# A change to a kernel

A Trainium2 kernel in Tile for eight cores. Each change is traced through the code before it is run; then its result is given, and at the end why.

## The inputs

From the reference program:

~~~python
D_MODEL = 1024
BATCH = 1
SEQ = 256
DEPTH = 1
CHUNK = 64
Q_BLOCK = 128
EPS = 1e-6
N_HEADS = 16
N_KV_HEADS = 4
HEAD_DIM = 64
ROPE_DIM = HEAD_DIM // 4
ROPE_THETA = 500000.0
IDX_HEADS = 8
IDX_DIM = 64
TOPK_MAX = 256
SSD_D_INNER = 2 * D_MODEL
SSD_HEAD_DIM = 64
SSD_HEADS = SSD_D_INNER // SSD_HEAD_DIM
SSD_GROUPS = 4
SSD_STATE = 128
SSD_CONV = 4
SSD_XBC = SSD_D_INNER + 2 * SSD_GROUPS * SSD_STATE
N_EXPERT_GROUPS = 4
EXPERTS_PER_GROUP = 8
EXPERT_TOPK = 2
EXPERT_HIDDEN = 256
Q_W = N_HEADS * HEAD_DIM
KV_W = N_KV_HEADS * HEAD_DIM
IQ_W = IDX_HEADS * IDX_DIM
SPLITS = (Q_W, KV_W, KV_W, IQ_W, IDX_DIM, IDX_HEADS, SSD_D_INNER, SSD_XBC, SSD_HEADS, D_MODEL, D_MODEL)
IN_PROJ_W = sum(SPLITS)
kernel_name = "hybrid_dsa_ssd_hiermoe_block"
~~~

The reference program's inputs, by name, type and shape, before any split over the cores:

~~~text
x: bfloat16 [1, 256, 1024]
attn_norm: bfloat16 [1, 1024]
w_in: bfloat16 [1, 1024, 9320]
q_norm: bfloat16 [1, 64]
k_norm: bfloat16 [1, 64]
idx_k_norm: bfloat16 [1, 64]
conv_w: bfloat16 [1, 4, 3072]
conv_b: bfloat16 [1, 3072]
dt_bias: bfloat16 [1, 32]
a_log: bfloat16 [1, 32]
d_skip: bfloat16 [1, 32]
ssd_norm: bfloat16 [1, 2048]
w_attn_branch: bfloat16 [1, 1024, 1024]
w_ssd_branch: bfloat16 [1, 2048, 1024]
w_out: bfloat16 [1, 1024, 1024]
ffn_norm: bfloat16 [1, 1024]
w_route_group: bfloat16 [1, 1024, 4]
b_route_group: bfloat16 [1, 4]
w_route_expert: bfloat16 [1, 1024, 32]
b_route_expert: bfloat16 [1, 32]
w_gate: bfloat16 [1, 4, 8, 1024, 256]
w_up: bfloat16 [1, 4, 8, 1024, 256]
w_down: bfloat16 [1, 4, 8, 256, 1024]
~~~

## The kernel

This version passes the check below. Parts that the changes do not touch are left out, as marked.

~~~python
import numpy as np
import concourse.bass as bass
from concourse import mybir
from concourse.kernels.custom_comms import mesh
F32 = mybir.dt.float32
BF = mybir.dt.bfloat16
ACT = mybir.ActivationFunctionType
ALU = mybir.AluOpType
AX = mybir.AxisListType
G = [list(range(8))]
C8 = ("core_a", "core_b", "hbm")
NEG = -1.0e30
EPS = 1e-6
def input_shard_spec():
    return {
        "w_attn_branch": (None, None, C8),
        "w_ssd_branch": (None, None, C8),
        "w_gate": (None, ("core_a", "core_b"), "hbm", None, None),
        "w_up": (None, ("core_a", "core_b"), "hbm", None, None),
        "w_down": (None, ("core_a", "core_b"), "hbm", None, None),
    }
def _tables():
# ... lines 23 to 36 left out
    ident = np.eye(128)
# ... lines 38 to 58 left out
    adm = np.where((r[None, :] // 64) <= (r[:, None] // 64), 0.0, NEG).astype(np.float32)
    own = np.arange(8)[:, None, None] * 16 + np.arange(2)[None, :, None] * 128 + np.arange(16)[None, None, :]
    own = own.reshape(8, 32)
    cs4 = np.stack([np.tile(cos_[:, own], (1, 1, 4)) for cos_ in (cos2, sin2)], 2)
# ... lines 63 to 70 left out
def kernel(tc, ins, outs):
    nc = tc.nc
    V, S, P, T, Q = nc.vector, nc.scalar, nc.gpsimd, nc.tensor, nc.sync
# ... lines 74 to 85 left out
    with tc.sbuf_pool(name="sb", bufs=1) as sb, tc.sbuf_pool(name="sp_", bufs=12) as sp_, tc.sbuf_pool(name="lp_", bufs=4) as lp_, tc.psum_pool(name="pp", bufs=8) as pp:
        def st(name, shape, dt=F32, tag=None):
            return sb.tile(shape, dt, name=name, tag=tag or name)
        def tm(name, shape, dt=F32):
            n = int(np.prod(shape[1:])) * (4 if dt == F32 else 2)
            assert n <= 2048
            return (lp_ if n > 1024 else sp_).tile(shape, dt, name=name, tag="x")
        def ps(name, dt=F32):
            return pp.tile([128, 512 if dt == F32 else 1024], dt, name=name, tag="b")
# ... lines 95 to 101 left out
        S.dma_start(out=gAb[:], in_=ins["attn_norm"][0].rearrange("(k p) -> p k", p=128))
        S.dma_start(out=tabb[:, 0:128], in_=tabb_d[:, 0:128])
        wi = ins["w_in"][0].rearrange("(k p) n -> p k n", p=128)
        def wload(name, off, n, tag=None):
            w = st(name, [128, 8, n], BF, tag=tag)
            Q.dma_start(out=w[:], in_=wi[:, :, bass.ds(off, n)])
            return w
        gB1 = st("gB1", [128, 3, 64], BF)
        S.dma_start(out=gB1[:, 0, :], in_=ins["idx_k_norm"][:, :].to_broadcast([128, 64]))
# ... lines 111 to 123 left out
        P.dma_start(out=cs4[:].rearrange("p a n -> p (a n)"), in_=cs_d[:, bass.ds(pidp * 512, 512)])
# ... lines 125 to 127 left out
        P.dma_start(out=rw[0:4, 256:512].rearrange("j (a c) -> j a c", a=2), in_=cw[:, 2048:3072].rearrange("j (a c) -> j a c", a=2)[:, :, bass.ds(grpp * 128, 128)])
        P.dma_start(out=rw[4:5, 256:512].rearrange("j (a c) -> j a c", a=2), in_=cb[:, 2048:3072].rearrange("j (a c) -> j a c", a=2)[:, :, bass.ds(grpp * 128, 128)])
        P.dma_start(out=rw[0:4, 0:256], in_=cw[:, bass.ds(pidp * 256, 256)])
        P.dma_start(out=rw[4:5, 0:256], in_=cb[:, bass.ds(pidp * 256, 256)])
        hv = st("hv", [128, 3, 4], BF)
        for j, nm in enumerate(["dt_bias", "a_log", "d_skip"]):
            P.dma_start(out=hv[:, j, :], in_=ins[nm][:, bass.ds(pidp * 4, 4)].to_broadcast([128, 4]))
        adm = st("adm", [32, 256])
        P.dma_start(out=adm[:], in_=adm_d[bass.ds(pidp * 32, 32), :])
        vec = st("vec", [10, 128], BF)
        P.dma_start(out=vec[8:10, :], in_=ins["ssd_norm"][0, bass.ds(pidp * 256, 256)].rearrange("(j p) -> j p", p=128))
        xo = st("xo", [32, 1024], BF, tag="xo")
        P.dma_start(out=xo[:], in_=x.rearrange("(t r) n -> t r n", t=2)[:, bass.ds(pidp * 16, 16), :])
# ... lines 141 to 157 left out
        rb = st("rb", [32, 36], BF)
        Q.dma_start(out=rb[:, 0:4], in_=ins["b_route_group"][:, :].to_broadcast([32, 4]))
        Q.dma_start(out=rb[:, 4:36], in_=ins["b_route_expert"][:, :].to_broadcast([32, 32]))
        wrb = st("wrb", [128, 8, 36], BF)
        Q.dma_start(out=wrb[:, :, 0:4], in_=ins["w_route_group"][0].rearrange("(k p) n -> p k n", p=128))
# ... lines 163 to 173 left out
        o = 0
        def tb(n):
            nonlocal o
            a = tab[:, o:o + n]; o += n
            return a
        ident, perm, c16, s16, u0, sel, mske, msko = [tb(n) for n in (128, 128, 32, 32, 256, 32, 8, 8)]
        tri = u0[:, 0:128]
        identb, neg2 = tabb[:, 0:128], tabb[:, 128:384]
        sel3 = tabb[0:96, 384:896]
        slt = tabb[:, 896:960]
        ones = st("ones", [128, 128])
        V.memset(ones[:], 1.0)
        onesb = st("onesb", [128, 128], BF)
        V.memset(onesb[:], 1.0)
# ... lines 188 to 190 left out
        V.memset(eps[:], EPS)
        def rpow(o_, i_, shape_ap):
            P.tensor_tensor(o_, i_, shape_ap, ALU.pow)
        ET = mybir.EngineType
        def projT(name, lhs):
            p_ = ps(name)
            for k in range(8):
                for hl in range(2):
                    T.matmul(p_[:, 0:256], lhsT=lhs(k), rhs=xhl[:, k, hl, :], start=(k == 0 and hl == 0), stop=(k == 7 and hl == 1))
            return p_
        def projN(p_, t, n, w):
            for k in range(8):
                for hl in range(2):
                    T.matmul(p_[:, 0:n], lhsT=xhl[:, k, hl, t * 128:(t + 1) * 128], rhs=w(k), start=(k == 0 and hl == 0), stop=(k == 7 and hl == 1))
# ... lines 205 to 208 left out
        junk = st("junk", [128, 1024], BF)
        es = st("es", [128, 2])
        ms = st("ms", [128, 2])
        rstd = st("rstd", [128, 2])
        RS = st("RS", [128, 256])
        cc = c16.rearrange("p (t d) -> p t d", t=2)
        sn = s16.rearrange("p (t d) -> p t d", t=2)
        with tc.manual_schedule(engines={ET.PE, ET.Activation, ET.DVE}):
            V.tensor_copy(gA[:], gAb[:])
            for k2 in range(4):
# ... lines 219 to 223 left out
                for kk in range(2):
                    k = 2 * k2 + kk
                    S.activation(xhl[:, k, 0, :], tp[:, kk * 256:(kk + 1) * 256], ACT.Copy, scale=gA[:, k:k + 1])
                for kk in range(2):
                    k = 2 * k2 + kk
# ... lines 229 to 231 left out
            for t in range(2):
                p_ = ps("pi")
                projN(p_, t, 76, lambda k: wA[:, k, 512:588])
                pi.append(p_)
            A1 = st("A1", [128, 2, 76])
            for t in range(2):
                S.activation(junk[:], xt[:, t, :], ACT.Square, accum_out=ss[:, t:t + 1])
                S.activation(A1[:, t, :], pi[t][:, 0:76], ACT.Copy)
            V.tensor_scalar(ms[:], ss[:], 1.0 / 1024, EPS, op0=ALU.mult, op1=ALU.add)
            V.tensor_scalar(es[:], ms[:], EPS, None, op0=ALU.mult)
            S.activation(rstd[:], ms[:], ACT.Ln)
            S.activation(rstd[:], rstd[:], ACT.Exp, scale=-0.5)
            iqp = ps("iqp")
            for j in range(4):
# ... lines 246 to 250 left out
            for t in range(2):
                T.matmul(iwp[:, 0:8], lhsT=cs4[:, 2 + t, :], rhs=A1[:, t, 64:72], start=t == 0, stop=t == 1)
            ik = A1[:, :, 0:64]
            sq1_ = tm("sq1_", [128, 2, 64])
            hs1 = st("hs1", [128, 2])
            V.tensor_tensor(sq1_[:], ik, ik, ALU.mult)
            V.reduce_sum(hs1[:], sq1_[:], axis=AX.X)
            V.scalar_tensor_tensor(hs1[:], hs1[:], 1.0 / 64, es[:], op0=ALU.mult, op1=ALU.add)
            S.activation(hs1[:], hs1[:], ACT.Ln)
            S.activation(hs1[:], hs1[:], ACT.Exp, scale=-0.5)
            S.activation(iqs[:], iqp[:, 0:128], ACT.Copy)
            gBi = st("gBi", [128, 64])
            V.tensor_copy(gBi[:], gB1[:, 0, :])
            for t in range(2):
                V.scalar_tensor_tensor(A1[:, t, 0:64], A1[:, t, 0:64], hs1[:, t:t + 1], gBi[:], op0=ALU.mult, op1=ALU.mult)
            r1_ = st("ri1", [128, 2, 16])
            r2_ = st("ri2", [128, 2, 16])
            V.tensor_tensor(r1_[:], A1[:, :, 0:16], cc, ALU.mult)
            for j in range(2):
                V.tensor_tensor(r2_[:, :, j * 8:j * 8 + 8], A1[:, :, 8 - j * 8:16 - j * 8], sn[:, :, j * 8:j * 8 + 8], ALU.mult)
            V.tensor_tensor(A1[:, :, 0:16], r1_[:], r2_[:], ALU.add)
            iqpp = ps("iqpp")
            T.matmul(iqpp[:, 0:128], lhsT=perm, rhs=iqs[:], start=True, stop=True)
            iqt1 = tm("iqt1", [128, 128])
            rsp = ps("rsp")
            for t in range(2):
                dg = tm(f"dg{t}", [128, 128])
                V.tensor_scalar(dg[:], ident, rstd[:, t:t + 1], None, op0=ALU.mult)
                T.matmul(rsp[:, t * 128:(t + 1) * 128], lhsT=ones[:], rhs=dg[:], start=True, stop=True)
            V.tensor_tensor(iqt1[:], iqs[:], cs4[:, 0, :], ALU.mult)
            iqt2 = tm("iqt2", [128, 128])
            V.tensor_tensor(iqt2[:], iqpp[:, 0:128], cs4[:, 1, :], ALU.mult)
            iqT = st("iqT", [128, 128])
            V.tensor_tensor(iqT[:], iqt1[:], iqt2[:], ALU.add)
            S.activation(RS[:], rsp[:, 0:256], ACT.Copy)
            pB = projT("xp", lambda k: w_B[:, k, :])
            ikT = st("ikT", [128, 256])
            tq = ps("tq")
            for t in range(2):
                for b in range(2):
                    T.matmul(tq[b * 64:(b + 1) * 64, t * 128:(t + 1) * 128], lhsT=A1[:, t, 0:64], rhs=ident, start=True, stop=True)
            S.activation(ikT[:], tq[:, 0:256], ACT.Copy)
            vp2 = ps("vp2", BF)
            for i in range(4):
                T.transpose(vp2[:, 16 * i:16 * i + 5], rw[:, i * 128:(i + 1) * 128], identb[0:5, 0:5])
            vvc = st("vvc", [128, 4, 5])
            iws = st("iws", [128, 2])
            iwj = st("iwj", [128, 8])
            wdg = st("wdg", [128, 2, 32])
            for a, mk in enumerate((mske, msko)):
                V.scalar_tensor_tensor(iwj[:], iwp[:, 0:8], 1.0, mk, op0=ALU.mult, op1=ALU.mult, accum_out=iws[:, a:a + 1])
            for a in range(2):
                V.tensor_scalar(wdg[:, a, :], sel, iws[:, a:a + 1], None, op0=ALU.mult)
            hvf = st("hvf", [128, 3, 4])
            V.tensor_copy(hvf[:], hv[:])
            dtb = st("dtb", [128, 2, 4])
            for t in range(2):
                V.scalar_tensor_tensor(dtb[:, t, :], A1[:, t, 72:76], rstd[:, t:t + 1], hvf[:, 0, :], op0=ALU.mult, op1=ALU.add)
            dab = st("dab", [128, 2, 4])
            V.tensor_scalar(dab[:], dtb[:], -1.0, None, op0=ALU.mult)
            V.tensor_tensor(dab[:], dab[:], dtb[:], ALU.min)
            rel = st("rel", [128, 2, 256], tag="rel")
            for a in range(2):
                sp = ps("sp")
                T.matmul(sp[:, 0:256], lhsT=iqT[a * 64:(a + 1) * 64, :], rhs=ikT[a * 64:(a + 1) * 64, :], start=True, stop=True)
                S.activation(rel[:, a, :], sp[:, 0:256], ACT.Relu)
            S.activation(dab[:], dab[:], ACT.Exp)
            S.activation(dab[:], dab[:], ACT.Ln, bias=1.0)
            Aab = st("Aab", [128, 4])
            S.activation(Aab[:], hvf[:, 1, :], ACT.Exp)
            S.preload_act_table_set("exp_and_others")
            V.tensor_copy(vvc[:], vp2[:, 0:64].rearrange("p (i j) -> p i j", i=4)[:, :, 0:5])
            xc = st("xc", [128, 4, 260], tag="xc")
            P.memset(xc[:, :, 0:3], 0.0)
            sc = st("sc", [128, 4, 256], tag="xt")
            acc = {}
            def cv0(i, p_):
                if p_ is None:
                    V.tensor_tensor(xc[:, i, 3:259], xc[:, i, 3:259], RS[:], ALU.mult)
                else:
                    V.tensor_tensor(xc[:, i, 3:259], p_[:, 0:256], RS[:], ALU.mult)
                acc[i] = tm(f"acc{i}", [128, 256])
                S.activation(acc[i][:], xc[:, i, 0:256], ACT.Identity, scale=vvc[:, i, 0:1], bias=vvc[:, i, 4:5])
            def cvj(i, j):
                V.scalar_tensor_tensor(acc[i][:], xc[:, i, j:j + 256], vvc[:, i, j:j + 1], acc[i][:], op0=ALU.mult, op1=ALU.add)
            def cvt(i):
                th = tm(f"th{i}", [128, 256])
                S.activation(th[:], acc[i][:], ACT.Tanh, scale=0.5)
                return th
            def cvs(i, th):
                V.scalar_tensor_tensor(sc[:, i, :], th[:], 1.0, acc[i][:], op0=ALU.add, op1=ALU.mult)
            dtv = st("dtv", [128, 2, 4])
            dtA = st("dtA", [128, 2, 4])
            dth = st("dth", [128, 2, 4])
            cv0(2, pB)
            pC = ps("xp")
            def cproj(ks):
                for k in ks:
                    for hl in range(2):
                        T.matmul(pC[:, 0:256], lhsT=w_C[:, k, :], rhs=xhl[:, k, hl, :], start=(k == 0 and hl == 0), stop=(k == 7 and hl == 1))
            cproj(range(4))
            scp = ps("scp")
            for a in range(2):
                T.matmul(scp[0:32, 0:256], lhsT=wdg[:, a, :], rhs=rel[:, a, :], start=a == 0, stop=a == 1)
            cproj(range(4, 8))
            cvj(2, 1)
            cvj(2, 2)
            cvj(2, 3)
            V.scalar_tensor_tensor(dtv[:], dtb[:], 0.0, dab[:], op0=ALU.max, op1=ALU.add)
            V.scalar_tensor_tensor(dtA[:], dtv[:], -1.0, Aab[:].unsqueeze(1).to_broadcast([128, 2, 4]), op0=ALU.mult, op1=ALU.mult)
            V.tensor_scalar(dth[:], dtv[:], 0.5, None, op0=ALU.mult)
            th2 = cvt(2)
            wk = st("wk", [32, 256])
            V.tensor_tensor(wk[:], scp[0:32, 0:256], adm[:], ALU.add)
            pq = []
            for t in range(2):
                p_ = ps("pq")
                projN(p_, t, 256, lambda k: wA[:, k, 588:844])
                pq.append(p_)
            acp = ps("acp")
            T.matmul(acp[:, 0:4], lhsT=tri, rhs=dtA[:, 0, :], start=True, stop=True)
            T.matmul(acp[:, 4:8], lhsT=ones[:], rhs=dtA[:, 0, :], start=True, stop=False)
            T.matmul(acp[:, 4:8], lhsT=tri, rhs=dtA[:, 1, :], start=False, stop=True)
            att = ps("att")
            T.matmul(att[0:4, 0:256], lhsT=dtA[:, 0, :], rhs=u0, start=True, stop=False)
            T.matmul(att[0:4, 128:256], lhsT=dtA[:, 1, :], rhs=tri, start=False, stop=True)
            a3 = st("a3", [96, 256], BF)
            P.memset(a3[:], 0.0)
            ar = st("ar", [4, 256])
            px = [projT("xp", lambda k: w_x[:, k, i * 128:(i + 1) * 128]) for i in range(2)]
            m8 = st("m8", [32, 8])
            nac = st("nac", [128, 2, 4])
            def rnd(n=1):
                for _ in range(n):
                    V.max(m8[:], wk[:])
                    V.match_replace(wk[:], m8[:], wk[:], -3.0e38)
            V.max(m8[:], wk[:])
            cvs(2, th2)
            V.match_replace(wk[:], m8[:], wk[:], -3.0e38)
            rnd()
            V.tensor_scalar(nac[:].rearrange("p a h -> p (a h)"), acp[:, 0:8], -1.0, None, op0=ALU.mult)
            S.activation(ar[:], att[0:4, 0:256], ACT.Copy)
            V.max(m8[:], wk[:])
            cv0(3, pC)
            V.match_replace(wk[:], m8[:], wk[:], -3.0e38)
            V.max(m8[:], wk[:])
            V.match_replace(wk[:], m8[:], wk[:], -3.0e38)
            cvj(3, 1)
            V.max(m8[:], wk[:])
            cvj(3, 2)
            V.match_replace(wk[:], m8[:], wk[:], -3.0e38)
            cvj(3, 3)
            th3 = cvt(3)
            rnd()
            cvs(3, th3)
            rnd()
            A = st("A", [128, 2, 3, 64], tag="A")
            VP = st("VP", [128, 2, 2, 128])
            P.memset(VP[:], 0.0)
            for t in range(2):
                S.activation(A[:, t].rearrange("p h d -> p (h d)"), pq[t][:, 0:192], ACT.Copy)
            for t in range(2):
                for hh in range(2):
                    S.activation(VP[:, t, hh, hh * 64:hh * 64 + 64], pq[t][:, 192:256], ACT.Copy, scale=rstd[:, t:t + 1])
            for i in range(2):
                S.activation(xc[:, i, 3:259], px[i][:, 0:256], ACT.Copy)
            rnd()
            mb = st("mb", [32, 256], BF)
            V.tensor_scalar(mb[:], wk[:], -1.0e38, NEG, op0=ALU.is_gt, op1=ALU.mult)
            MB = st("MB", [128, 2, 256], BF)
            mesh.tile_mesh_allgather_device(tc, MB[:], mb[:], "R (t p) k -> S (R p) t k", sizes={"t": 2}, replica_groups=G, stream="a")
            P.tensor_copy(a3[0:4, :], ar[:])
            P.tensor_tensor(ar[:], ar[:], a3[0:4, :], ALU.subtract)
            ah = st("ah", [4, 256], BF)
            P.tensor_copy(ah[:], ar[:])
            P.tensor_copy(a3[32:36, :], ah[:])
            P.tensor_tensor(ar[:], ar[:], ah[:], ALU.subtract)
            P.tensor_copy(a3[64:68, :], ar[:])
            gB = st("gB", [128, 3, 64])
            P.tensor_scalar(gB[:, 0:2, :], gB1[:, 1, :].unsqueeze(1).to_broadcast([128, 2, 64]), 0.125, None, op0=ALU.mult)
            P.tensor_copy(gB[:, 2, :], gB1[:, 2, :])
            sq = tm("sq", [128, 2, 3, 64])
            P.tensor_tensor(sq[:], A[:], A[:], ALU.mult)
            hr = st("hr", [128, 2, 3])
            V.reduce_sum(hr[:], sq[:], axis=AX.X)
            V.scalar_tensor_tensor(hr[:], hr[:], 1.0 / 64, es[:].unsqueeze(2).to_broadcast([128, 2, 3]), op0=ALU.mult, op1=ALU.add)
            ths = []
            for i in range(2):
                cv0(i, None)
                for j in range(1, 4):
                    cvj(i, j)
                ths.append(cvt(i))
            for i in range(2):
                cvs(i, ths[i])
        rpow(hr[:], hr[:], mhalf[:, 0:6].rearrange("p (a b) -> p a b", a=2))
        P.tensor_tensor(A[:], A[:], hr[:].unsqueeze(3).to_broadcast([128, 2, 3, 64]), ALU.mult)
        P.tensor_tensor(A[:], A[:], gB[:].unsqueeze(1).to_broadcast([128, 2, 3, 64]), ALU.mult)
        q1_ = st("rq1", [128, 2, 3, 16])
        q2_ = st("rq2", [128, 2, 3, 16])
        P.tensor_tensor(q1_[:], A[:, :, :, 0:16], cc.unsqueeze(2).to_broadcast([128, 2, 3, 16]), ALU.mult)
        for j in range(2):
            P.tensor_tensor(q2_[:, :, :, j * 8:j * 8 + 8], A[:, :, :, 8 - j * 8:16 - j * 8], sn[:, :, j * 8:j * 8 + 8].unsqueeze(2).to_broadcast([128, 2, 3, 8]), ALU.mult)
        P.tensor_tensor(A[:, :, :, 0:16], q1_[:], q2_[:], ALU.add)
        with tc.manual_schedule(engines={ET.PE}):
            vp3 = ps("vp3", BF)
            T.transpose(vp3[:, 0:10], vec[:], identb[0:10, 0:10])
            vv = st("vv", [128, 10])
            V.tensor_copy(vv[:], vp3[:, 0:10])
            gF, gS = vv[:, 0:8], vv[:, 8:10]
            xoT = st("xoT", [128, 8, 32])
            op_ = ps("op_", BF)
            for k in range(8):
                T.transpose(op_[:, k * 32:(k + 1) * 32], xo[:, k * 128:(k + 1) * 128], identb[0:32, 0:32])
            S.activation(xoT[:].rearrange("p k q -> p (k q)"), op_[:, 0:256], ACT.Copy)
            zs = st("zs", [128, 2, 256], tag="junk")
            for i in range(2):
                zp = projT("zp", lambda k: w_z[:, k, i * 128:(i + 1) * 128])
                zz = tm(f"zz{i}", [128, 256])
                S.activation(zz[:], zp[:, 0:256], ACT.Copy)
                P.tensor_tensor(zz[:], zz[:], RS[:], ALU.mult)
                zt = tm(f"zt{i}", [128, 256])
                S.activation(zt[:], zz[:], ACT.Tanh, scale=0.5)
                V.scalar_tensor_tensor(zs[:, i, :], zt[:], 1.0, zz[:], op0=ALU.add, op1=ALU.mult)
            hT = st("hT", [64, 3, 256])
            for h in range(3):
                tq2 = ps("tq2")
                for t in range(2):
                    T.transpose(tq2[0:64, t * 128:(t + 1) * 128], A[:, t, h, :], ident)
                S.activation(hT[:, h, :], tq2[0:64, 0:256], ACT.Copy)
            yap = ps("yap")
            nm_ = st("nm_", [128, 2, 2]); sm_ = st("sm_", [128, 2, 2]); rc_ = st("rc_", [128, 2, 2])
            lps, pes = [], []
            for t in range(2):
                n = 128 * (t + 1)
                lp = ps("lp")
                T.matmul(lp[:, 0:2 * n], lhsT=identb, rhs=MB[:, t, 0:n].unsqueeze(1).to_broadcast([128, 2, n]), start=True, stop=False)
                for h in range(2):
                    T.matmul(lp[:, h * n:(h + 1) * n], lhsT=hT[:, h, t * 128:(t + 1) * 128], rhs=hT[:, 2, 0:n], start=False, stop=h == 1)
                lps.append(lp)
            for t in range(2):
                n = 128 * (t + 1)
                lv = lps[t][:, 0:2 * n].rearrange("p (h n) -> p h n", h=2)
                V.reduce_max(nm_[:, t, :], lv, axis=AX.X)
                V.tensor_scalar(nm_[:, t, :], nm_[:, t, :], -1.0, None, op0=ALU.mult)
                pe = tm(f"pe{t}", [128, 2, n])
                for h in range(2):
                    S.activation(pe[:, h, :], lv[:, h, :], ACT.Exp, bias=nm_[:, t, h:h + 1], accum_out=sm_[:, t, h:h + 1])
                V.reciprocal(rc_[:, t, :], sm_[:, t, :])
                for h in range(2):
                    V.tensor_scalar(pe[:, h, :], pe[:, h, :], rc_[:, t, h:h + 1], None, op0=ALU.mult)
# ... lines 501 to 505 left out
            T.matmul(gp2[:, 0:128], lhsT=sc[:, 2, 128:256], rhs=sc[:, 3, 128:256], start=True, stop=True)
            S.activation(Gs[:, 0:256], gp[:, 0:256], ACT.Copy, scale=0.25)
            S.activation(Gs[:, 256:384], gp2[:, 0:128], ACT.Copy, scale=0.25)
            Xd = st("Xd", [128, 2, 256], tag="xo")
            for t in range(2):
                xtp = ps("xtp")
                for i in range(2):
                    T.transpose(xtp[:, i * 128:(i + 1) * 128], sc[:, i, t * 128:(t + 1) * 128], ident)
                V.tensor_tensor(Xd[:, t, :].rearrange("p (h d) -> p h d", h=4), xtp[:, 0:256].rearrange("p (h d) -> p h d", h=4), dth[:, t, :].unsqueeze(2).to_broadcast([128, 4, 64]), ALU.mult)
            Dc = st("Dc", [128, 2])
            V.tensor_scalar(Dc[0:64, :], hvf[0:64, 2, 0::2], 0.5, None, op0=ALU.mult)
            V.tensor_scalar(Dc[64:128, :], hvf[64:128, 2, 1::2], 0.5, None, op0=ALU.mult)
            dec4 = st("dec4", [128, 4, 384], tag="xo4")
            for h in range(4):
# ... lines 520 to 523 left out
                T.matmul(bp[:, 256:384], lhsT=identb, rhs=neg2[:, 0:128], start=False, stop=True)
                S.activation(dec4[:, h, 0:256], bp[:, 0:256], ACT.Exp, bias=nac[:, 0, h:h + 1])
                S.activation(dec4[:, h, 256:384], bp[:, 256:384], ACT.Exp, bias=nac[:, 1, h:h + 1])
            pTs = []
            for h in range(2):
                pt = ps("pt")
                T.transpose(pt[:, 0:128], pes[0][:, h, :], ident)
                T.transpose(pt[:, 128:256], pes[1][:, h, 0:128], ident)
                T.transpose(pt[:, 256:384], pes[1][:, h, 128:256], ident)
                pT = tm(f"pT{h}", [128, 384])
                if h:
                    S.activation(pT[:], pt[:, 0:384], ACT.Copy)
                else:
                    V.tensor_copy(pT[:], pt[:, 0:384])
                pTs.append(pT)
            ySx = st("ySx", [128, 2, 512], BF)
            yS = ySx[:, :, 0:512].rearrange("p a (b f) -> p a b f", b=2)
            ysq = st("ysq", [128, 2, 256], tag="rel")
            YSx = st("YSx", [128, 2, 8, 512], BF, tag="big")
            YS = YSx[:, :, :, 0:512].rearrange("p a r (b f) -> p r a b f", b=2)
            def ypart(i):
                yp = ps("yp")
                for h2 in range(2):
# ... lines 547 to 551 left out
                    T.matmul(oo[:, 128:256], lhsT=Xd[:, 1, h * 64:(h + 1) * 64], rhs=dec[:, 256:384], start=False, stop=True)
                ya_ = tm(f"ya{i}", [128, 256])
                V.scalar_tensor_tensor(ya_[:], sc[:, i, :], Dc[:, i:i + 1], yp[:, 0:256], op0=ALU.mult, op1=ALU.add)
                V.tensor_tensor(ya_[:], ya_[:], zs[:, i, :], ALU.mult)
                S.activation(ysq[:, i, :], ya_[:], ACT.Square)
                S.activation(yS[:, i, 0, :], ya_[:], ACT.Copy, scale=gS[:, i:i + 1])
                V.scalar_tensor_tensor(yS[:, i, 1, :], ya_[:], gS[:, i:i + 1], yS[:, i, 0, :], op0=ALU.mult, op1=ALU.subtract)
                mesh.tile_mesh_allgather_device(tc, YSx[:, i], ySx[:, i], "R p f -> S p R f", replica_groups=G, stream=f"s{i}")
            ypart(0)
            for h in range(2):
                pT = pTs[h]
                T.matmul(yap[:, 0:256], lhsT=VP[:, 0, h, :], rhs=pT[:, 0:256], start=h == 0, stop=False)
                T.matmul(yap[:, 128:256], lhsT=VP[:, 1, h, :], rhs=pT[:, 256:384], start=False, stop=h == 1)
            yA = st("yA", [128, 2, 256], BF)
            S.activation(yA[:, 0, :], yap[:, 0:256], ACT.Copy)
            V.tensor_tensor(yA[:, 1, :], yap[:, 0:256], yA[:, 0, :], ALU.subtract)
            YA = st("YA", [128, 8, 2, 256], BF, tag="xc")
            mesh.tile_mesh_allgather_device(tc, YA[:].rearrange("p r a f -> p r (a f)"), yA[:].rearrange("p a f -> p (a f)"), "R p f -> S p R f", replica_groups=G, stream="a")
            ypart(1)
            rsh = st("rsh", [128, 2])
            V.tensor_scalar(rsh[:], rstd[:], 0.5, None, op0=ALU.mult)
            gts = st("gts", [128, 2, 256], tag="A")
            gpp = []
            for t in range(2):
                p_ = ps("gpp")
                projN(p_, t, 256, lambda k: w_g[:, k, :, :].rearrange("p a n -> p (a n)"))
                gpp.append(p_)
            for t in range(2):
                S.activation(gts[:, t, :], gpp[t][:, 0:256], ACT.Tanh, scale=rsh[:, t:t + 1])
            sspp = ps("sspp")
            for t in range(2):
                for i in range(2):
                    T.matmul(sspp[:, t:t + 1], lhsT=ysq[:, i, t * 128:(t + 1) * 128], rhs=ones[:, 0:1], start=i == 0, stop=i == 1)
            sso = st("sso", [128, 2])
            V.tensor_copy(sso[:], sspp[:, 0:2])
            SSo = st("SSo", [128, 8, 2])
            mesh.tile_mesh_allgather_device(tc, SSo[:], sso[:], "R p f -> S p R f", replica_groups=G, stream="q")
        mg = st("mg", [128, 8, 2, 2, 16], BF)
        mga, sgs = [], []
        for t in range(2):
            sl = slice(t * 128, (t + 1) * 128)
            pa = ps("pa")
            for R in range(8):
                for hl in range(2):
                    T.matmul(pa[:, 0:128], lhsT=YA[:, R, hl, sl], rhs=wa[:, R, :], start=(R == 0 and hl == 0), stop=(R == 7 and hl == 1))
            m2 = tm(f"m2{t}", [128, 128])
            V.scalar_tensor_tensor(m2[:], gts[:, t, 0:128], 1.0, pa[:, 0:128], op0=ALU.add, op1=ALU.mult)
            mga.append(m2)
            sgs.append(ps("sg"))
        Rg = st("Rg", [128, 2, 4])
        ssg = st("ssg", [128, 2, 4])
        sv = SSo[:].rearrange("p (g two) t -> p t g two", two=2)
        V.tensor_tensor(ssg[:], sv[:, :, :, 0], sv[:, :, :, 1], ALU.add)
        V.tensor_scalar(ssg[:], ssg[:], 1.0 / 2048, EPS, op0=ALU.mult, op1=ALU.add)
        rpow(Rg[:], ssg[:], mhalf[:, 0:8].rearrange("p (a b) -> p a b", a=2))
        RD = st("RD", [128, 2, 4, 128], tag="w_C")
        for t in range(2):
            for g in range(4):
                V.tensor_scalar(RD[:, t, g, :], ident, Rg[:, t, g:g + 1], 0.5, op0=ALU.mult, op1=ALU.mult)
        for i in range(2):
            for t in range(2):
# ... lines 613 to 617 left out
        for t in range(2):
            sg = sgs[t]
            g4 = tm(f"g4{t}", [128, 4, 128])
            V.scalar_tensor_tensor(g4[:], gts[:, t, 128:256].unsqueeze(1).to_broadcast([128, 4, 128]), 1.0, sg[:].rearrange("p (g n) -> p g n", g=4), op0=ALU.add, op1=ALU.mult)
            tp2 = ps("tp2")
            T.matmul(tp2[:, 0:128], lhsT=mga[t][:], rhs=ident, start=True, stop=False)
            for g in range(4):
                T.matmul(tp2[:, 0:128], lhsT=g4[:, g, :], rhs=RD[:, t, g, :], start=False, stop=g == 3)
            src = tp2[:, 0:128].rearrange("p (s q) -> p s q", s=8)
            S.activation(mg[:, :, 0, t, :], src, ACT.Copy)
            V.tensor_tensor(mg[:, :, 1, t, :], src, mg[:, :, 0, t, :], ALU.subtract)
        MG = st("MG", [128, 8, 64], BF)
        mesh.tile_mesh_alltoall_device(tc, MG[:], mg[:].rearrange("p s a b q -> p s (a b q)"), "R p S f -> S p R f", replica_groups=G)
        xp1 = ps("xp1")
        for d in range(8):
# ... lines 633 to 635 left out
        xv = xp1[:].rearrange("p (d a q) -> p d a q", d=8, a=2)
        V.scalar_tensor_tensor(x1[:], xv[:, :, 0, :], 0.5, xoT[:], op0=ALU.mult, op1=ALU.add)
        V.scalar_tensor_tensor(x1[:], xv[:, :, 1, :], 0.5, x1[:], op0=ALU.mult, op1=ALU.add)
        hg = tm("hg", [128, 8, 32])
        V.tensor_tensor(hg[:], x1[:], gF.unsqueeze(2).to_broadcast([128, 8, 32]), ALU.mult)
        h16 = st("h16", [128, 8, 32], BF)
        S.activation(h16[:], hg[:], ACT.Copy)
        HT = st("HT", [128, 8, 256], BF, tag="xo4")
        mesh.tile_mesh_allgather_device(tc, HT[:], h16[:].rearrange("p d q -> p (d q)"), "R p f -> S p R f", replica_groups=G, stream="h")
        sq1 = tm("sq1", [128, 8, 32])
        V.tensor_tensor(sq1[:], x1[:], x1[:], ALU.mult)
        sr = st("sr", [128, 32])
        V.reduce_sum(sr[:], sq1[:].rearrange("p d q -> p q d"), axis=AX.X)
        np_ = ps("np_")
        T.matmul(np_[0:32, 0:1], lhsT=sr[:], rhs=ones[:, 0:1], start=True, stop=True)
        r1 = st("r1", [32, 1])
        V.tensor_scalar(r1[:], np_[0:32, 0:1], 1.0 / 1024, EPS, op0=ALU.mult, op1=ALU.add)
        rpow(r1[:], r1[:], mhalf[0:32, 0:1])
        rd = st("rd", [32, 32])
        V.tensor_scalar(rd[:], ident[0:32, 0:32], r1[:], None, op0=ALU.mult)
        rpb = ps("rpb")
        T.matmul(rpb[:, 0:32], lhsT=ones[0:32, :], rhs=rd[:], start=True, stop=True)
        r1f = st("r1f", [128, 32])
        V.tensor_copy(r1f[:], rpb[:, 0:32])
        R1 = st("R1", [128, 8, 32], tag="RS")
        mesh.tile_mesh_allgather_device(tc, R1[:], r1f[:], "R p f -> S p R f", replica_groups=G, stream="r")
        wrf = st("wrf", [128, 8, 36])
        P.tensor_copy(wrf[:], wrb[:])
# ... lines 664 to 666 left out
        lg = st("lg", [32, 36])
        V.scalar_tensor_tensor(lg[:], rp[0:32, 0:36], r1[:], rb[:], op0=ALU.mult, op1=ALU.add)
        gm = st("gm", [32, 4])
        V.reduce_max(gm[:, 0:1], lg[:, 0:4], axis=AX.X)
        V.tensor_scalar(gm[:, 1:2], gm[:, 0:1], -1.0, None, op0=ALU.mult)
        ge = st("ge", [32, 4])
        S.activation(ge[:], lg[:, 0:4], ACT.Exp, bias=gm[:, 1:2], accum_out=gm[:, 2:3])
        goh = st("goh", [32, 4])
        V.tensor_scalar(goh[:], lg[:, 0:4], gm[:, 0:1], NEG, op0=ALU.is_lt, op1=ALU.mult)
        el = st("el", [32, 32])
        V.tensor_tensor(el[:].rearrange("p (g e) -> p g e", g=4), lg[:, 4:36].rearrange("p (g e) -> p g e", g=4), goh[:].unsqueeze(2).to_broadcast([32, 4, 8]), ALU.add)
        t8 = st("t8", [32, 8])
        V.max(t8[:], el[:])
        nv = st("nv", [32, 4])
        V.tensor_scalar(nv[:, 0:1], t8[:, 0:1], -1.0, None, op0=ALU.mult)
        S.activation(nv[:, 1:2], t8[:, 1:2], ACT.Exp, bias=nv[:, 0:1])
        V.tensor_scalar(nv[:, 1:2], nv[:, 1:2], 1.0, gm[:, 2:3], op0=ALU.add, op1=ALU.mult)
        V.reciprocal(nv[:, 2:3], nv[:, 1:2])
        V.tensor_scalar(nv[:, 2:3], nv[:, 2:3], 0.5, None, op0=ALU.mult)
        ex = st("ex", [32, 32])
        S.activation(ex[:], el[:], ACT.Exp, bias=nv[:, 0:1])
        cm = st("cm", [32, 32])
        V.scalar_tensor_tensor(cm[:], el[:], t8[:, 1:2], ex[:], op0=ALU.is_ge, op1=ALU.mult)
        V.tensor_scalar(cm[:], cm[:], nv[:, 2:3], r1[:], op0=ALU.mult, op1=ALU.mult)
        cd = st("cd", [32, 32, 32], BF)
        V.tensor_tensor(cd[:], cm[:].unsqueeze(2).to_broadcast([32, 32, 32]), ident[0:32, 0:32].unsqueeze(1).to_broadcast([32, 32, 32]), ALU.mult)
        cbs = st("cbs", [128, 8, 128], BF, tag="w_B")
        cdf = cd[:].rearrange("p a b -> p (a b)")
        def bcast_c():
          for i in range(2):
            cp = ps("cp")
            T.matmul(cp[:], lhsT=onesb[0:32, :], rhs=cdf[:, i * 512:(i + 1) * 512], start=True, stop=True)
            S.activation(cbs[:].rearrange("p s f -> p (s f)")[:, i * 512:(i + 1) * 512], cp[:], ACT.Copy)
        CB = st("CB", [128, 8, 4, 32], BF, tag="w_C")
        gu = {}
        dn = [[ps("dn") for _ in range(2)] for _ in range(2)]
        with tc.manual_schedule(engines={ET.PE}):
            for e in range(5):
                if e < 4:
                    for f in range(2):
# ... lines 707 to 713 left out
                        ap_, up_ = pr
                        th = tm(f"eth{e}{f}", [128, 256])
                        gg = tm(f"eg{e}{f}", [128, 256])
                        V.tensor_tensor(gg[:], ap_[:, 0:256], R1[:].rearrange("p r q -> p (r q)"), ALU.mult)
                        S.activation(th[:], gg[:], ACT.Tanh, scale=0.5)
                        V.scalar_tensor_tensor(th[:], th[:], 1.0, gg[:], op0=ALU.add, op1=ALU.mult)
                        V.tensor_tensor(th[:], th[:], up_[:, 0:256], ALU.mult)
                        gu[e, f] = th
                if e == 0:
                    bcast_c()
                    mesh.tile_mesh_alltoall_device(tc, CB[:].rearrange("p r e q -> p r (e q)"), cbs[:], "R p S f -> S p R f", replica_groups=G)
                if e == 0:
                    continue
# ... lines 727 to 734 left out
            for hf in range(2):
                S.activation(po[:, 0, hf, :], dn[0][hf][:], ACT.Copy)
                V.tensor_copy(po[:, 1, hf, :], dn[1][hf][:])
            PO = st("PO", [128, 2, 2, 512], BF, tag="w_z")
# ... lines 739 to 754 left out
        FO = st("FO", [32, 8, 1024], BF, tag="big")
# ... lines 756 to 760 left out
~~~

## The check

Each version is built for the chip and then run in the instruction-level simulator with its race detector on. The run must end, and the outputs must be finite and agree with the reference within bounds. A version can fail by a data race, a semaphore race, a deadlock, NaN or inf, wrong values, a read of memory that it has not written, or a refusal by the build. The simulator fills memory that was never written with NaN and refuses most reads of bytes that still belong to an earlier tile. Tile gives a tile its slot at its first write; tiles of one tag take their slots in the order in which the code first writes them, while other ready work may be reordered; a deadlock over slots is found when the kernel is built. The race detector takes semaphore waits and drains, with what follows from them, as order. Queue order serves between TensorE's matmuls and transposes, except in the row-tile case below; on another engine it does not order a compute instruction's write after an earlier compute instruction's read, whatever the distance. It also counts as data races, when nothing orders them, two engines on one PSUM bank and 32-partition quadrant, reads included; two matmuls from different row tiles of one tiling mode into one bank and quadrant; and two Pool instructions in which different Q7 cores both read or both write the same 16 partitions, the cores being counted from each operand's start partition. A wait on an engine's compute instruction covers its earlier compute instructions. Most reads of SBUF or PSUM bytes last written under another tensor's name are refused, padding included.

## Change 1, to the kernel above

~~~diff
--- before.py
+++ after.py
@@ -301,24 +301,11 @@
                 V.scalar_tensor_tensor(iwj[:], iwp[:, 0:8], 1.0, mk, op0=ALU.mult, op1=ALU.mult, accum_out=iws[:, a:a + 1])
             for a in range(2):
                 V.tensor_scalar(wdg[:, a, :], sel, iws[:, a:a + 1], None, op0=ALU.mult)
-            hvf = st("hvf", [128, 3, 4])
-            V.tensor_copy(hvf[:], hv[:])
-            dtb = st("dtb", [128, 2, 4])
-            for t in range(2):
-                V.scalar_tensor_tensor(dtb[:, t, :], A1[:, t, 72:76], rstd[:, t:t + 1], hvf[:, 0, :], op0=ALU.mult, op1=ALU.add)
-            dab = st("dab", [128, 2, 4])
-            V.tensor_scalar(dab[:], dtb[:], -1.0, None, op0=ALU.mult)
-            V.tensor_tensor(dab[:], dab[:], dtb[:], ALU.min)
             rel = st("rel", [128, 2, 256], tag="rel")
             for a in range(2):
                 sp = ps("sp")
                 T.matmul(sp[:, 0:256], lhsT=iqT[a * 64:(a + 1) * 64, :], rhs=ikT[a * 64:(a + 1) * 64, :], start=True, stop=True)
                 S.activation(rel[:, a, :], sp[:, 0:256], ACT.Relu)
-            S.activation(dab[:], dab[:], ACT.Exp)
-            S.activation(dab[:], dab[:], ACT.Ln, bias=1.0)
-            Aab = st("Aab", [128, 4])
-            S.activation(Aab[:], hvf[:, 1, :], ACT.Exp)
-            S.preload_act_table_set("exp_and_others")
             V.tensor_copy(vvc[:], vp2[:, 0:64].rearrange("p (i j) -> p i j", i=4)[:, :, 0:5])
             xc = st("xc", [128, 4, 260], tag="xc")
             P.memset(xc[:, :, 0:3], 0.0)
@@ -343,6 +330,19 @@
             dtA = st("dtA", [128, 2, 4])
             dth = st("dth", [128, 2, 4])
             cv0(2, pB)
+            hvf = st("hvf", [128, 3, 4])
+            V.tensor_copy(hvf[:], hv[:])
+            dtb = st("dtb", [128, 2, 4])
+            for t in range(2):
+                V.scalar_tensor_tensor(dtb[:, t, :], A1[:, t, 72:76], rstd[:, t:t + 1], hvf[:, 0, :], op0=ALU.mult, op1=ALU.add)
+            dab = st("dab", [128, 2, 4])
+            V.tensor_scalar(dab[:], dtb[:], -1.0, None, op0=ALU.mult)
+            V.tensor_tensor(dab[:], dab[:], dtb[:], ALU.min)
+            S.activation(dab[:], dab[:], ACT.Exp)
+            S.activation(dab[:], dab[:], ACT.Ln, bias=1.0)
+            Aab = st("Aab", [128, 4])
+            S.activation(Aab[:], hvf[:, 1, :], ACT.Exp)
+            S.preload_act_table_set("exp_and_others")
             pC = ps("xp")
             def cproj(ks):
                 for k in ks:
@@ -356,9 +356,6 @@
             cvj(2, 1)
             cvj(2, 2)
             cvj(2, 3)
-            V.scalar_tensor_tensor(dtv[:], dtb[:], 0.0, dab[:], op0=ALU.max, op1=ALU.add)
-            V.scalar_tensor_tensor(dtA[:], dtv[:], -1.0, Aab[:].unsqueeze(1).to_broadcast([128, 2, 4]), op0=ALU.mult, op1=ALU.mult)
-            V.tensor_scalar(dth[:], dtv[:], 0.5, None, op0=ALU.mult)
             th2 = cvt(2)
             wk = st("wk", [32, 256])
             V.tensor_tensor(wk[:], scp[0:32, 0:256], adm[:], ALU.add)
@@ -387,38 +384,48 @@
             V.max(m8[:], wk[:])
             cvs(2, th2)
             V.match_replace(wk[:], m8[:], wk[:], -3.0e38)
+            V.scalar_tensor_tensor(dtv[:], dtb[:], 0.0, dab[:], op0=ALU.max, op1=ALU.add)
+            V.scalar_tensor_tensor(dtA[:], dtv[:], -1.0, Aab[:].unsqueeze(1).to_broadcast([128, 2, 4]), op0=ALU.mult, op1=ALU.mult)
+            V.tensor_scalar(dth[:], dtv[:], 0.5, None, op0=ALU.mult)
             rnd()
-            V.tensor_scalar(nac[:].rearrange("p a h -> p (a h)"), acp[:, 0:8], -1.0, None, op0=ALU.mult)
-            S.activation(ar[:], att[0:4, 0:256], ACT.Copy)
             V.max(m8[:], wk[:])
             cv0(3, pC)
             V.match_replace(wk[:], m8[:], wk[:], -3.0e38)
-            V.max(m8[:], wk[:])
-            V.match_replace(wk[:], m8[:], wk[:], -3.0e38)
-            cvj(3, 1)
-            V.max(m8[:], wk[:])
-            cvj(3, 2)
-            V.match_replace(wk[:], m8[:], wk[:], -3.0e38)
-            cvj(3, 3)
-            th3 = cvt(3)
-            rnd()
-            cvs(3, th3)
-            rnd()
             A = st("A", [128, 2, 3, 64], tag="A")
             VP = st("VP", [128, 2, 2, 128])
             P.memset(VP[:], 0.0)
             for t in range(2):
                 S.activation(A[:, t].rearrange("p h d -> p (h d)"), pq[t][:, 0:192], ACT.Copy)
+            sq = tm("sq", [128, 2, 3, 64])
+            P.tensor_tensor(sq[:], A[:], A[:], ALU.mult)
             for t in range(2):
                 for hh in range(2):
                     S.activation(VP[:, t, hh, hh * 64:hh * 64 + 64], pq[t][:, 192:256], ACT.Copy, scale=rstd[:, t:t + 1])
+            S.activation(ar[:], att[0:4, 0:256], ACT.Copy)
+            V.max(m8[:], wk[:])
+            cvj(3, 1)
+            V.match_replace(wk[:], m8[:], wk[:], -3.0e38)
+            cvj(3, 2)
+            V.max(m8[:], wk[:])
+            cvj(3, 3)
+            th3 = cvt(3)
+            V.match_replace(wk[:], m8[:], wk[:], -3.0e38)
+            rnd()
+            hr = st("hr", [128, 2, 3])
+            V.max(m8[:], wk[:])
+            V.reduce_sum(hr[:], sq[:], axis=AX.X)
+            V.match_replace(wk[:], m8[:], wk[:], -3.0e38)
+            V.scalar_tensor_tensor(hr[:], hr[:], 1.0 / 64, es[:].unsqueeze(2).to_broadcast([128, 2, 3]), op0=ALU.mult, op1=ALU.add)
             for i in range(2):
                 S.activation(xc[:, i, 3:259], px[i][:, 0:256], ACT.Copy)
-            rnd()
+            V.max(m8[:], wk[:])
+            cvs(3, th3)
+            V.match_replace(wk[:], m8[:], wk[:], -3.0e38)
             mb = st("mb", [32, 256], BF)
             V.tensor_scalar(mb[:], wk[:], -1.0e38, NEG, op0=ALU.is_gt, op1=ALU.mult)
             MB = st("MB", [128, 2, 256], BF)
             mesh.tile_mesh_allgather_device(tc, MB[:], mb[:], "R (t p) k -> S (R p) t k", sizes={"t": 2}, replica_groups=G, stream="a")
+            V.tensor_scalar(nac[:].rearrange("p a h -> p (a h)"), acp[:, 0:8], -1.0, None, op0=ALU.mult)
             P.tensor_copy(a3[0:4, :], ar[:])
             P.tensor_tensor(ar[:], ar[:], a3[0:4, :], ALU.subtract)
             ah = st("ah", [4, 256], BF)
@@ -429,11 +436,6 @@
             gB = st("gB", [128, 3, 64])
             P.tensor_scalar(gB[:, 0:2, :], gB1[:, 1, :].unsqueeze(1).to_broadcast([128, 2, 64]), 0.125, None, op0=ALU.mult)
             P.tensor_copy(gB[:, 2, :], gB1[:, 2, :])
-            sq = tm("sq", [128, 2, 3, 64])
-            P.tensor_tensor(sq[:], A[:], A[:], ALU.mult)
-            hr = st("hr", [128, 2, 3])
-            V.reduce_sum(hr[:], sq[:], axis=AX.X)
-            V.scalar_tensor_tensor(hr[:], hr[:], 1.0 / 64, es[:].unsqueeze(2).to_broadcast([128, 2, 3]), op0=ALU.mult, op1=ALU.add)
             ths = []
             for i in range(2):
                 cv0(i, None)
@@ -472,11 +474,15 @@
                 S.activation(zt[:], zz[:], ACT.Tanh, scale=0.5)
                 V.scalar_tensor_tensor(zs[:, i, :], zt[:], 1.0, zz[:], op0=ALU.add, op1=ALU.mult)
             hT = st("hT", [64, 3, 256])
-            for h in range(3):
-                tq2 = ps("tq2")
+            tq2 = ps("tq2")
+            for h in range(2):
                 for t in range(2):
-                    T.transpose(tq2[0:64, t * 128:(t + 1) * 128], A[:, t, h, :], ident)
-                S.activation(hT[:, h, :], tq2[0:64, 0:256], ACT.Copy)
+                    T.transpose(tq2[0:64, h * 256 + t * 128:h * 256 + (t + 1) * 128], A[:, t, h, :], ident)
+            tk2 = ps("tk2")
+            for t in range(2):
+                T.transpose(tk2[0:64, t * 128:(t + 1) * 128], A[:, t, 2, :], ident)
+            V.tensor_copy(hT[:, 0:2, :].rearrange("p h n -> p (h n)"), tq2[0:64, :])
+            S.activation(hT[:, 2, :], tk2[0:64, 0:256], ACT.Copy)
             yap = ps("yap")
             nm_ = st("nm_", [128, 2, 2]); sm_ = st("sm_", [128, 2, 2]); rc_ = st("rc_", [128, 2, 2])
             lps, pes = [], []
@@ -576,16 +582,17 @@
                 p_ = ps("gpp")
                 projN(p_, t, 256, lambda k: w_g[:, k, :, :].rearrange("p a n -> p (a n)"))
                 gpp.append(p_)
+                if t == 0:
+                    sspp = ps("sspp")
+                    for t in range(2):
+                        for i in range(2):
+                            T.matmul(sspp[:, t:t + 1], lhsT=ysq[:, i, t * 128:(t + 1) * 128], rhs=ones[:, 0:1], start=i == 0, stop=i == 1)
+                    sso = st("sso", [128, 2])
+                    V.tensor_copy(sso[:], sspp[:, 0:2])
+                    SSo = st("SSo", [128, 8, 2])
+                    mesh.tile_mesh_allgather_device(tc, SSo[:], sso[:], "R p f -> S p R f", replica_groups=G, stream="q")
             for t in range(2):
                 S.activation(gts[:, t, :], gpp[t][:, 0:256], ACT.Tanh, scale=rsh[:, t:t + 1])
-            sspp = ps("sspp")
-            for t in range(2):
-                for i in range(2):
-                    T.matmul(sspp[:, t:t + 1], lhsT=ysq[:, i, t * 128:(t + 1) * 128], rhs=ones[:, 0:1], start=i == 0, stop=i == 1)
-            sso = st("sso", [128, 2])
-            V.tensor_copy(sso[:], sspp[:, 0:2])
-            SSo = st("SSo", [128, 8, 2])
-            mesh.tile_mesh_allgather_device(tc, SSo[:], sso[:], "R p f -> S p R f", replica_groups=G, stream="q")
         mg = st("mg", [128, 8, 2, 2, 16], BF)
         mga, sgs = [], []
         for t in range(2):
~~~

### Trace

1. The diff, hunk by hunk.
 - (a) @@301: `hvf`, `dtb`, `dab`, the Exp/Ln pair, `Aab` and the table preload leave their place around the `rel` loop.
 - (b) @@343: the same lines come back after `cv0(2, pB)` and before `pC`. The tiles are [128,3,4], [128,2,4] and [128,4].
 - (c) @@356: the three VectorE lines that write `dtv`, `dtA` and `dth` are removed from before `th2 = cvt(2)`.
 - (d) @@387: those three lines are added after the first `max`/`cvs(2, th2)`/`match_replace` group. `A`, `VP`, `sq`, `hr`, `ar` and `cvj(3, ·)` are interleaved with the top-k rounds. `nac` moves behind the mesh allgather of `mb`.
 - (e) @@429: the old `sq` and `hr` lines are removed.
 - (f) @@472: `tq2` becomes one PSUM tile for two heads, and `tk2` holds the third head. The copies are one on VectorE and one on ScalarE.
 - (g) @@576: `sspp`, `sso` and `SSo` with its gather move inside the `gpp` loop, under `if t == 0`.

2. Hunks (a) and (b): who reads the moved names before their new place? `hvf[:, 0, :]` is read by `dtb`, and `hvf[:, 1, :]` by `Aab`, both inside the moved block. `hvf[0:64, 2, 0::2]` is read at `Dc`, far later. `dtb` needs `A1[:, t, 72:76]` and `rstd`. Column 72 onward of `A1` is written by `S.activation(A1[:, t, :], pi[t][:, 0:76], ACT.Copy)`, and the rope lines touch only columns 0 to 63. `rstd` is finished by its Exp. Inside the block the order is copy, `dtb`, `dab` times -1, min, Exp, Ln, `Aab`, so each operand has a writer ahead of it. `cv0(2, pB)` now comes before the Exp and Ln, but its `ACT.Identity` reads only `xc` and `vvc`, and `V.tensor_copy(vvc[:], ...)` still stands before it. This move is sound.

3. Hunks (c) and (d): where do the readers of `dtA` stand relative to its new writer? The line numbers decide it. Hunk (c) ends at old line 364, `V.tensor_tensor(wk[:], scp[0:32, 0:256], adm[:], ALU.add)`, with an offset of -3. Hunk (d) opens at old line 387, new line 384, again an offset of -3. Old lines 365 to 386 therefore stay unchanged. In order they are: the `pq` loop; `acp = ps("acp")`; three matmuls; `att = ps("att")`; two matmuls; `a3`, its memset, `ar`, `px`, `m8`, `nac`; and the definition of `rnd`.

4. The code order after the change, with every access to `dtA`:
 - `dtA = st("dtA", [128, 2, 4])` is only the tile call; nothing is written.
 - `T.matmul(acp[:, 0:4], lhsT=tri, rhs=dtA[:, 0, :], start=True, stop=True)` reads columns 0 to 3.
 - `T.matmul(acp[:, 4:8], lhsT=ones[:], rhs=dtA[:, 0, :], ...)` reads them again.
 - `T.matmul(acp[:, 4:8], lhsT=tri, rhs=dtA[:, 1, :], ...)` reads columns 4 to 7.
 - The two `att` matmuls read `lhsT=dtA[:, 0, :]` and `lhsT=dtA[:, 1, :]`.
 - Then come `V.max`, `cvs(2, th2)` and `V.match_replace`.
 - Only then does `V.scalar_tensor_tensor(dtA[:], dtv[:], -1.0, Aab[:]...)` write it.
 All five reads come before the only write.

5. Could a dependency turn this round, so that the matmuls wait for the write? Dependencies are taken from the traced access history. A read with no earlier write gets no read-after-write edge, and the later write gets a write-after-read edge to the read. PE and DVE both stand under `tc.manual_schedule(engines={ET.PE, ET.Activation, ET.DVE})`, which fixes only each engine's own order; it is the write-after-read edge that keeps the matmuls ahead of the VectorE line. The matmuls are ordered first.

6. Could an earlier writer of those bytes exist under the name `dtA`? The tag is the name `"dtA"`, in pool `sb` with one slot. The printed code has one tile call and one writer. No memset of it is printed, and the handle is created just before `cv0(2, pB)`; everything from there to the `acp` matmuls is printed. So the bytes are either never written, hence NaN in the simulator, or left from something else. The tile also has no slot yet, because a slot comes with the first write. The read therefore fails either as a tile read before it is written or as a read of unwritten bytes. If it were let through, `acp`, `nac`, `ar` and `dec4` would all inherit NaN. The failure sits in the first `acp` matmul, on every core and every schedule.

7. The neighbours of that move, briefly. `dtv` is written immediately before `dtA` and read by `dth`, all on VectorE, and Tile adds the waits. `dth` is first read at `Xd`, later. Only `dtA` has early readers.

8. The rest of (d). `sq` now follows the two copies that fill `A`; its size is 2·3·64·4 = 1536 bytes, so it comes from `lp_`. `hr` reads `sq` after it is written. `ar` is written by ScalarE from `att` before `P.tensor_copy(a3[0:4, :], ar[:])`. `nac` reads `acp` after the gather is issued and before `dec4` needs it. No new `ps` tile is requested between `px` and `nac`, so the later release of `acp` blocks nothing there. `cvs(3, th3)` follows `th3`, and the number of `max`/`match_replace` pairs must be kept. The old order is 1, rnd, 1, 1, 1, rnd, rnd, rnd = 8. The new order is 1, rnd, 1, 1, 1, rnd, 1, 1 = 8. The top-k depth is unchanged.

9. Hunk (f). `tq2` uses columns h·256 + t·128, that is 0 to 511 fp32, or 2048 bytes, which is one bank. The transposes are fp32 and accumulate nothing, so clearing written bits between them loses no data, as the Trainium skill's PSUM page says of several transposes in one bank. `hT[:, 0:2, :]` as 512 columns matches `tq2[0:64, :]`. `tk2` is a separate tile, so the ScalarE read of it and the VectorE read of `tq2` fall in different banks.

10. Hunk (g). The inner `for t in range(2)` rebinds `t`, but the outer iterator still yields 1 next, and `gpp.append(p_)` precedes the block. `ysq[:, 0]` and `ysq[:, 1]` are written by `ypart(0)` and `ypart(1)`, both earlier. `ones` has its memset. This closes.

11. Weighing. One fault stands, the read of `dtA` by the `acp` and `att` matmuls before its only write, and it is certain on every schedule. The other hunks trace clean. The forecast is that this version fails by reading memory that was never written, with a build-time stop over the slotless tile as the less likely form of the same fault.

Verdict before the run: it reads memory that it has not written, or goes out of bounds (chance of passing: 2 in 100).

### Result

The version read memory that it had not written, or went out of bounds.

~~~text
concourse.bass_interp.WorkerFailure: Worker process crashed during simulation: 1 (exit code 1), 2 (exit code 1), 3 (exit code 1), 4 (exit code 1), 5 (exit code 1), 6 (exit code 1), 7 (exit code 1), 8 (exit code 1)
Worker 1 raised RuntimeError: Attempt to read data for sbuf tensor dtA_451 (id: 71) accessed memory that's uninitialized
(The other workers' errors are in this exception's `raised`, and on stderr.)
~~~

## Trying a fix

Steps 3 to 6 found this fault: the message's `dtA_451` is tile `dtA`, read by the first `acp` matmul before its only write. Id 71 identifies the tensor and 1 to 8 the workers. The `dtv` and `dtA` writes must precede those matmuls; `dth` can stay late.

~~~diff
--- before.py
+++ after.py
@@ -365,4 +365,6 @@
                 projN(p_, t, 256, lambda k: wA[:, k, 588:844])
                 pq.append(p_)
+            V.scalar_tensor_tensor(dtv[:], dtb[:], 0.0, dab[:], op0=ALU.max, op1=ALU.add)
+            V.scalar_tensor_tensor(dtA[:], dtv[:], -1.0, Aab[:].unsqueeze(1).to_broadcast([128, 2, 4]), op0=ALU.mult, op1=ALU.mult)
             acp = ps("acp")
             T.matmul(acp[:, 0:4], lhsT=tri, rhs=dtA[:, 0, :], start=True, stop=True)
@@ -385,6 +387,4 @@
             cvs(2, th2)
             V.match_replace(wk[:], m8[:], wk[:], -3.0e38)
-            V.scalar_tensor_tensor(dtv[:], dtb[:], 0.0, dab[:], op0=ALU.max, op1=ALU.add)
-            V.scalar_tensor_tensor(dtA[:], dtv[:], -1.0, Aab[:].unsqueeze(1).to_broadcast([128, 2, 4]), op0=ALU.mult, op1=ALU.mult)
             V.tensor_scalar(dth[:], dtv[:], 0.5, None, op0=ALU.mult)
             rnd()
~~~

Both halves of `dtA` are written before all five matmul reads, from `dtb`, `dab` and `Aab`, which are complete by then. VectorE waits only for earlier work, so no cycle arises. From `pC` to the second `px` there are eight PSUM tiles, and all eight slots suffice. The remaining risk is a second fault in the interleaved Pool work or the later gather, which the early stop hid; it looks small. Chance of passing: 88 in 100.

The patched version passed the check.

The run confirms that writing `dtA` before its five matmul reads lets the version pass; the patched version was not run on a chip. The patch cures the fault. It gives up the late place of the `dtv` and `dtA` lines behind the first top-k group, while `dth` stays there. The other hunks passed together, so none is proven alone.

## Why change 1 failed

The deciding rule is that a matmul's read of a tile needs a writer earlier in the traced code; it comes from the kernel's order and the checker's message. Before the change, the VectorE write stood ahead of the matmuls, so Tile made them wait for it. The message gives the tensor and not the instruction; the first `acp` matmul is likely. A chip would be harmed: the matmuls would take whatever SBUF held there, and `nac`, `ar` and `dec4` would be built on it (not run).

The trace in hindsight. Steps 3 to 6 decided it, and they rest on printed lines alone. The offsets of -3, the eight top-k rounds in both orders, the 1536 bytes of `sq` and the 2048 bytes of `tq2` recount correctly. The result settles the doubt in steps 6 and 11: the build went through, and the stop came in simulation. The patched version keeps the `tq2`, `sspp` and `nac` changes, which supports steps 8 to 10. Step 7's claim that `dth` is first read at `Xd` passes over left-out lines 501 to 505, which does not matter here, as they too come after its write.

To carry over. When a change moves the only write of a tile later in a Tile kernel, list every reader between the old and the new place in the changed code, in changed and unchanged lines alike, using hunk header offsets where the diff skips lines. Any reader of those bytes found there reads before the write.
